# A change to a kernel

A Trainium2 kernel in raw Bass. Each change is traced through the code before it is run; then its result is given, and at the end why.

## The inputs

From the reference program:

~~~python
D_MODEL = 1024
BATCH = 1
SEQ = 1024
DEPTH = 1
DEC_BATCH = 1
DEC_SEQ = 32
PAST_LEN = 1024
CHUNK = 64
D_MIX = D_MODEL
RET_HEADS = 4
RET_DK = 128
RET_DV = 128
HG_HEADS = 4
HG_DK = 128
HG_DV = 128
RET_QK = RET_HEADS * RET_DK
RET_W = RET_HEADS * RET_DV
HG_QK = HG_HEADS * HG_DK
HG_W = HG_HEADS * HG_DV
IN_SIZES = (RET_QK, RET_QK, RET_W, RET_W, HG_QK, HG_QK, HG_W, HG_W)
D_IN = RET_QK * 2 + RET_W * 2 + HG_QK * 2 + HG_W * 2
N_GROUPS = 4
EXP_PER_GROUP = 4
N_EXPERTS = N_GROUPS * EXP_PER_GROUP
TOP_K = 2
D_EXPERT = 512
ROPE_BASE = 10000.0
EPS = 1e-6
kernel_name = "hymba_retention_hgrn2_hmoe_stream_step"
_drawn_inputs = setup_inputs
def setup_inputs(seed: int = 0) -> dict:
    key = jax.random.key(seed)
    ks = jax.random.split(key, 24)
    f32 = jnp.float32
    D = D_MODEL
    n = lambda k, shape, s: jax.random.normal(k, shape, f32) * s
    return {
        'x_prompt': n(ks[0], (BATCH, SEQ, D), 1.0),
        'x_sample': n(ks[1], (DEC_BATCH, DEC_SEQ, D), 1.0),
        'c_prompt': n(ks[2], (BATCH, D), 1.0),
        'c_sample': n(ks[3], (DEC_BATCH, D), 1.0),
        'state_ret': n(ks[4], (DEPTH, DEC_BATCH, RET_HEADS, RET_DK, RET_DV), 1.0),
        'state_hgrn': n(ks[5], (DEPTH, DEC_BATCH, HG_HEADS, HG_DK, HG_DV), 1.0),
        'W_ada': n(ks[6], (DEPTH, D, 6 * D), 0.5 * D ** -0.5),
        'b_ada': n(ks[7], (DEPTH, 6 * D), 0.02),
        'norm1_g': 1.0 + n(ks[8], (DEPTH, D), 0.02),
        'norm2_g': 1.0 + n(ks[9], (DEPTH, D), 0.02),
        'W_in': n(ks[10], (DEPTH, D, D_IN), D ** -0.5),
        'ret_norm_g': 1.0 + n(ks[11], (DEPTH, RET_W), 0.02),
        'hgrn_norm_g': 1.0 + n(ks[12], (DEPTH, HG_W), 0.02),
        'hgrn_lb_logits': n(ks[13], (DEPTH + 1, HG_QK), 0.5),
        'W_out': n(ks[14], (DEPTH, D_MIX, D), D_MIX ** -0.5),
        'W_router_group': n(ks[15], (DEPTH, D, N_GROUPS), D ** -0.5),
        'b_router_group': n(ks[16], (DEPTH, N_GROUPS), 0.01),
        'W_router_expert': n(ks[17], (DEPTH, D, N_EXPERTS), D ** -0.5),
        'b_router_expert': n(ks[18], (DEPTH, N_EXPERTS), 0.01),
        'W_gate_e': n(ks[19], (DEPTH, N_EXPERTS, D, D_EXPERT), D ** -0.5),
        'W_up_e': n(ks[20], (DEPTH, N_EXPERTS, D, D_EXPERT), D ** -0.5),
        'W_down_e': n(ks[21], (DEPTH, N_EXPERTS, D_EXPERT, D), D_EXPERT ** -0.5),
        'final_norm_g': 1.0 + n(ks[22], (D,), 0.02),
    }
def setup_inputs(seed=0):
    import zlib
    import numpy as np
    out = dict(_drawn_inputs(seed))
    spreads = {}
    factors = {'norm1_g': 2.866,
     'norm2_g': 5.837,
     'ret_norm_g': 8.0,
     'hgrn_norm_g': 8.0,
     'b_router_group': 8.0,
     'b_router_expert': 27.949,
     'final_norm_g': 7.836}
    for name, (base, spread) in spreads.items():
        noise = np.random.default_rng([zlib.crc32(name.encode()), seed]).standard_normal(out[name].shape)
        drawn = base * np.exp(spread * noise) if base else spread * noise
        out[name] = __import__('jax').numpy.asarray(drawn.astype(out[name].dtype))
    for name, factor in factors.items():
        out[name] = (out[name] * factor).astype(out[name].dtype)
    return out
~~~

## The kernel

This version passes the check below. Parts that the changes do not touch are left out, as marked.

~~~python
from contextlib import ExitStack
import numpy as np
import concourse.bass as bass
from concourse import mybir
F32 = mybir.dt.float32
F32R = mybir.dt.float32r
I32 = mybir.dt.int32
ALU = mybir.AluOpType
ACT = mybir.ActivationFunctionType
AX = mybir.AxisListType.X
P = 128
D = 1024
KD = D // P
# ... lines 14 to 16 left out
NTOK = SEQ + DEC
NP_T = SEQ // P
NT = NP_T + 1
# ... lines 20 to 22 left out
N_GROUPS = 4
PER_GROUP = 4
NE = N_GROUPS * PER_GROUP
F = 512
# ... lines 27 to 32 stand in the diff
W_OUT_AT = (4, 5, 0, 1, 2, 3, 4, 5)
UNIT_AT = (2560, 1536, 3584, 2048, 0, 512, 1024, 3072)
SLOTS = 2 * NTOK
ROWS = SLOTS + NT * P
PIECE = NTOK // 3
SCALE = float(np.float32(128.0) ** np.float32(-0.5))
LEVELS = (64, 32, 16, 8, 4, 2, 1)
SMALL = 5
# ... lines 41 to 47 stand in the diff
CONSTS = {**KEPT, **TABLES, **LATE}
N_KEPT, N_TABLES = sum(KEPT.values()), sum(TABLES.values())
AT = {name: at for part in (KEPT, TABLES, LATE) for name, at in zip(part, np.cumsum([0, *part.values()]).tolist())}
def width(i):
    return P if i < NP_T else DEC
def constants():
    f = np.float32
    c = {}
    c["ident"] = np.eye(P)
# ... lines 57 to 67 left out
    c["q_decay"] = np.broadcast_to(np.exp((j[None, None] + 1.0) * lg[None, :, None]), (P, HEADS, P))
    full, short = np.exp((P - 1.0 - j)[:, None] * lg), np.exp(np.maximum(DEC - 1.0 - j, 0)[:, None] * lg)
    c["k_decay"] = np.stack([full, short], -1) * SCALE
    c["s_decay"] = np.broadcast_to(np.stack([np.exp(P * lg), np.exp(DEC * lg)], -1), (P, HEADS, 2))
    m, l = np.arange(P)[:, None] % 32, np.arange(32)[None, :]
    masks = [(m // (2 * h) == l // (2 * h)) & (m % (2 * h) < h) & (l % (2 * h) >= h) for h in LEVELS[2:]]
    c["level_mask"] = np.stack([*masks, m == l], 1)
    m, l = np.arange(P)[:, None], np.arange(P)[None, :]
    c["own_block"] = m // 32 == l // 32
# ... lines 77 to 82 stand in the diff
    return np.concatenate([np.asarray(c[k], f).reshape(P, -1) for k in CONSTS], 1)
class Shared:
    def const(self, name, a=0, b=None):
        b = CONSTS[name] if b is None else b
        return (self.consts if name in KEPT else self.tables)[:, AT[name] + a:AT[name] + b]
def allocate(nc, ctx, phase):
    def sb(name, shape, dt=F32):
        return ctx.enter_context(nc.sbuf_tensor(f"{phase}_{name}", shape, dt))
    def ps(name, shape):
        return ctx.enter_context(nc.psum_tensor(f"{phase}_{name}", shape, F32))
    def sem(name):
        return ctx.enter_context(nc.semaphore(f"{phase}_{name}"))
    return sb, ps, sem
def carry(e, idle):
    e.sem_inc(idle, 1)
def f32(ap):
    return ap.bitcast(F32)
def phase_condition(nc, s):
    with ExitStack() as ctx:
        sb, ps, sem = allocate(nc, ctx, "condition")
        XB = 4
# ... lines 104 to 119 left out
        x_in = [sem(f"x_in{n}") for n in range(XB)]
        w_in = [sem(f"w_in{n}") for n in range(2)]
        c_silu, cols_t, cols_done = sem("c_silu"), sem("cols_t"), sem("cols_done")
        root_done, xn_done, xt_done = sem("root_done"), sem("xn_done"), sem("xt_done")
        xlow, xhigh = sem("xlow_copied"), sem("xhigh_copied")
        ada_done, ada_copied, mod_t, gain_done = sem("ada_done"), sem("ada_copied"), sem("mod_t"), sem("gain_done")
        h_done, hi_done, lo_done = sem("h_done"), sem("hi_done"), sem("lo_done")
# ... lines 127 to 130 left out
        ident = s.const("ident")
# ... lines 132 to 134 left out
        def _(sp):
            def x_tile(i):
                if i >= XB:
                    sp.wait_ge(xt_done, i - XB + 1)
                src = a["x_prompt"][0, i * P:(i + 1) * P, :] if i < NP_T else a["x_sample"][0]
                sp.dma_start(xt[0:width(i), i % XB, :], src).then_inc(x_in[i % XB], 16)
# ... lines 141 to 149 left out
            sp.dma_start(ident, a["consts"][:, AT["ident"]:AT["ident"] + P]).then_inc(const_in, 16)
            split = [(0, 8, a["c_prompt"][0]), (8, 16, a["c_sample"][0]), (16, 32, a["b_ada"][0, 0:2 * D]),
# ... lines 152 to 154 left out
            for lo, hi, src in split:
                sp.dma_start(rows[lo:hi, :], src.rearrange("(k p) -> k p", p=P)).then_inc(rows_in, 16)
# ... lines 157 to 173 left out
        def _(act):
            def copy_low(i):
                w = width(i)
                act.wait_ge(xt_done, i + 1)
                act.activation(h32[:, 0:4, i * P:i * P + w], ps_x[2 * (i % 2)][:, :, 0:w], ACT.Copy).then_inc(xlow, 1)
            def shifted(k, step):
                act.activation(h32[:, k, 0:SEQ], h32[:, k, 0:SEQ], ACT.Identity, scale=gain[:, k, 0:1],
                               bias=mod_col[:, k, 0:1]).then_inc(hi_done, 1)
                act.wait_ge(hi_done, step)
            def high(k):
                act.activation(s.h_hi[:, k, 0:SEQ], h32[:, k, 0:SEQ], ACT.Copy).then_inc(hi_done, 1)
            def high_parts(g):
# ... lines 186 to 189 left out
                act.activation(s.h_hi[:, k:k + 4, SEQ:NTOK], s.h_sample[:, k:k + 4, :], ACT.Copy).then_inc(hi_done, 1)
# ... lines 191 to 202 left out
            for i in range(NT):
                w = width(i)
                act.wait_ge(x_in[i % XB], 16 * (i // XB + 1))
# ... lines 206 to 224 left out
        def _(pe):
# ... lines 226 to 234 left out
            def turn_x(i):
# ... lines 236 to 243 left out
                last.then_inc(xt_done, 1)
# ... lines 245 to 265 left out
            pe.transpose(ps_mod[:, 0:56], rows[:, :], ident[0:56, 0:56]).then_inc(cols_t, 1)
# ... lines 267 to 281 left out
        def _(dve):
# ... lines 283 to 373 left out
def phase_mixers(nc, s):
    R = HEADS
    with ExitStack() as ctx:
        sb, ps, sem = allocate(nc, ctx, "mixers")
        raw = s.raw.rearrange("p u (k n) -> p u k n", k=KD)
        w_hi = sb("w_hi", [P, KD, 4, P], F32R)
# ... lines 380 to 400 left out
        turned = sb("turned", [P, 3, P])
# ... lines 402 to 419 left out
        ps_o = ps("ps_o", [P, 4, P])
# ... lines 421 to 423 left out
        wide, ps_cum, ps_a = ps_lv[:, 256:384], ps_lv[:, 384:512], ps_tr[:, 3, :]
        lv = ps_lv[:, 0:(SMALL + 1) * 32].rearrange("p (s l) -> p s l", l=32)
        raw_in = [sem(f"raw_in{n}") for n in range(4)]
        hi_done, lo_done, t_done, t_read = sem("hi_done"), sem("lo_done"), sem("t_done"), sem("t_read")
# ... lines 428 to 452 left out
        ident = s.const("ident")
# ... lines 454 to 462 left out
        def _(sp):
# ... lines 464 to 509 left out
            def late_stores(g):
                val = lambda v: v if isinstance(v, int) else sp.snap(v)
                head, after, added = val(g * 1), val(g * 9 + (9 + PRIMED)), val(g * 1 + (1 + PRIMED))
# ... lines 513 to 548 left out
        def _(pool):
# ... lines 550 to 576 left out
        def _(act):
            def split(u, raws, before):
                act.wait_ge(raw_in[u % 4], raws + 16 * (u // 4 + 1))
                if before is not None:
                    act.wait_ge(*before)
                act.activation(high_of(u), raw[:, u % 4], ACT.Copy).then_inc(hi_done, 1)
# ... lines 583 to 738 left out
        def _(pe):
# ... lines 740 to 935 left out
        def _(dve):
            def split(u, units):
                dve.wait_ge(hi_done, units + (u + 1))
                dve.tensor_tensor(low_of(u), raw[:, u % 4], f32(high_of(u)), ALU.subtract).then_inc(lo_done, 1)
# ... lines 940 to 942 left out
            with dve.Fori(0, R) as g:
# ... lines 944 to 957 left out
                def queries(i):
# ... lines 959 to 963 left out
                    lo = 0 if w == P else 2
                    dve.tensor_tensor(q_in[:, b, 0:w], decay[:, 8, 0:w], q, ALU.mult)
                    dve.tensor_tensor(q_lv[:, lo:7, 0:w], decay[:, 1 + lo:8, 0:w],
                                      q.unsqueeze(1).broadcast_to([P, 7 - lo, w]), ALU.mult).then_inc(ql_done, 1)
# ... lines 968 to 983 left out
                def state(i):
# ... lines 985 to 997 left out
                    dve.scalar_tensor_tensor(out=st[:, 1, :], in0=st[:, 1, :], scalar=last_f[:, i % 2:i % 2 + 1],
                                             in1=ps_s[:, 1, :], op0=ALU.mult, op1=ALU.add).then_inc(s_done, 1)
                def gated(i):
# ... lines 1001 to 1017 left out
                def scored(i):
# ... lines 1019 to 1029 left out
                    if w < P:
                        dve.tensor_reduce(a_hg[0:w, b, 0:w], levels, AX, ALU.add).then_inc(ah_done, 1)
                    else:
                        dve.tensor_reduce(a_dg[:, b, :], levels, AX, ALU.add).then_inc(summed, 1)
# ... lines 1034 to 1042 left out
                def rotary(i):
# ... lines 1044 to 1054 left out
                    pair = lambda t, half: t[0:w].rearrange("p (c a) d -> p c a d", a=2)[:, :, half, :]
# ... lines 1056 to 1091 left out
def phase_output(nc, s):
    with ExitStack() as ctx:
        sb, ps, sem = allocate(nc, ctx, "output")
        raw = s.raw
        w_rest = sb("w_hi", [P, KD - (CHUNKS - RAW), D], F32R)
        w_hi = [(s.w_in_more[:, k] if k < CHUNKS - RAW else w_rest[:, k - (CHUNKS - RAW)]) for k in range(KD)]
# ... lines 1098 to 1112 left out
        ps_o = [ps(f"ps_o{b}", [P, 2, 512]) for b in range(2)]
        ps_t = ps("ps_t", [P, KD, P])
        ps_l = ps("ps_l", [P, 512])
        ps_r = ps("ps_r", [P, 512])
        raw_in = [sem(f"raw_in{n}") for n in range(2)]
        o_in, x_in = [sem(f"o_in{n}") for n in range(2)], [sem(f"x_in{n}") for n in range(2)]
        rows_in, route_in = sem("rows_in"), sem("route_in")
        hi_done, lo_done, ohi_done, olo_done = sem("hi_done"), sem("lo_done"), sem("ohi_done"), sem("olo_done")
        gain_done, mm_done, gated, added, h_stored = (sem("gain_done"), sem("mm_done"), sem("gated"), sem("added"),
                                                      sem("h_stored"))
        root_done, rstd_step, scaled, h2_done = (sem("root_done"), sem("rstd_step"), sem("scaled"),
                                                 sem("h2_done"))
# ... lines 1125 to 1135 stand in the diff
        one_g = sb("one_group", [P, 3, 4])
        one_e = sb("one_expert", [P, 2, 3, 4])
        col = sb("col", [P, 3])
        group_w = sb("group_w", [P, 3])
        top = sb("top", [P, 2, 3])
        by_expert = sb("by_expert", [P, 3, NE])
        chosen = sb("chosen", [P, 2, NT, NE])
        both = sb("both", [P, NT, NE])
# ... lines 1144 to 1156 stand in the diff
        extra = sb("extra", [P, NE])
        tiles = sb("tiles", [P, NE + 1])
        slot_f = sb("slot_f", [P, 2, NT])
        block = ctx.enter_context(nc.Block(no_gpsimd_drain=True))
# ... lines 1161 to 1166 stand in the diff
                w = width(i)
                if i >= 2:
                    sp.wait_ge(olo_done, i - 1)
                src = s.o_scr.rearrange("(k p) t -> p k t", p=P)[:, :, i * P:i * P + w]
                sp.dma_start(o_raw[:, i % 2, :, 0:w], src).then_inc(o_in[i % 2], 16)
            def x_tile(i):
# ... lines 1173 to 1175 left out
                sp.dma_start(x_old[0:width(i), i % 2, :], src).then_inc(x_in[i % 2], 16)
# ... lines 1177 to 1184 left out
            sp.dma_start(mod[0][:, 0:1], mod_row(0)[:, 0:1].broadcast_to([P, 1, D])).then_inc(x_in[0], 16)
            o_tile(2)
            sp.dma_start(mod[0][:, 1:3], mod_row(0)[:, 1:3].broadcast_to([P, 2, D])).then_inc(rows_in, 16)
            sp.dma_start(gain[:, :], a["norm2_g"].broadcast_to([P, D])).then_inc(rows_in, 16)
            x_tile(1)
            sp.wait_ge(lo_done, KD)
            sp.dma_start(mod[1][0:DEC], mod_row(1).broadcast_to([DEC, 3, D])).then_inc(rows_in, 16)
# ... lines 1192 to 1195 left out
            sp.dma_start(b_route[:, 0:4], a["b_router_group"].broadcast_to([P, 4])).then_inc(route_in, 16)
            sp.dma_start(b_route[:, 4:20], a["b_router_expert"].broadcast_to([P, NE])).then_inc(route_in, 16)
            sp.wait_ge(cleared, 1)
            sp.dma_start(s.list_scr.rearrange("(p n) o -> p (n o)", p=P), no_token[:, :]).then_inc(list_clear, 16)
            for i in range(NT):
# ... lines 1201 to 1206 left out
                sp.dma_start(s.h_scr[i * P:i * P + w, :], h2[0:w, i % 2, :]).then_inc(h_stored, 16)
# ... lines 1208 to 1213 left out
            sp.wait_ge(mm_done, 2 * NT)
            for c in range(RAW, CHUNKS):
                load_chunk(sp, s, 0, c, s.more[:, c - RAW], prefetched)
            sp.dma_start(s.x_scr, x_dec[:, :]).then_inc(h_stored, 16)
            sp.wait_ge(h_stored, 16 * NT + 16)
            sp.wait_ge(prefetched, 32 * CHUNKS)
        @block.gpsimd
        def _(pool):
            pool.memset(no_token[:, :], 0).then_inc(cleared, 1)
# ... lines 1223 to 1235 stand in the diff
            def o_high(i):
                w = width(i)
                act.wait_ge(o_in[i % 2], 16 * (i // 2 + 1))
                if i >= 2:
                    act.wait_ge(mm_done, 2 * (i - 1))
                act.activation(o_hi[:, i % 2, :, 0:w], o_raw[:, i % 2, :, 0:w], ACT.Copy).then_inc(ohi_done, 1)
            def turned(i):
# ... lines 1243 to 1247 left out
            def exponentials(group):
                lo, hi = GROUPS[group]
                for n in range(2):
                    act.wait_ge(less_max, 2 * group + n + 1)
                    act.activation(probs[:, n, 0:hi - lo], probs[:, n, 0:hi - lo], ACT.Exp).then_inc(exp_done, 1)
            for k in range(KD):
                if k >= 6:
                    act.wait_ge(raw_in[k - 6], 16)
                act.activation(w_hi[k], raw[:, W_OUT_AT[k]], ACT.Copy).then_inc(hi_done, 1)
                if k == 1:
                    o_high(0)
            for i in range(NT):
# ... lines 1260 to 1273 left out
                act.activation(rstd[0:w, i:i + 1], rstd[0:w, i:i + 1], ACT.Exp, scale=-0.5).then_inc(root_done, 1)
                for group, (_, end) in enumerate(GROUPS[:-1]):
                    if i == end:
# ... lines 1277 to 1282 stand in the diff
                w = width(i)
                pe.wait_ge(h2_done, i + 1)
                pe.wait_ge(t_read, i)
                for k in range(KD):
                    last = pe.transpose(ps_t[:, k, 0:w], h2[0:w, i % 2, k * P:(k + 1) * P], ident[0:w, 0:w])
                last.then_inc(t_done, 1)
            def score(i):
                w = width(i)
                pe.wait_ge(t_read, i + 1)
                pe.wait_ge(l_read, i)
# ... lines 1293 to 1296 left out
            def count(group):
                pe.wait_ge(both_done, group + 1)
                pe.wait_ge(slots_done, group + 1)
# ... lines 1300 to 1303 left out
                last.then_inc(counted, 1)
            for i in range(NT):
                w, b = width(i), i % 2
                pe.wait_ge(olo_done, i + 1)
                if i >= 2:
                    pe.wait_ge(gated, i - 1)
                order = [(c, k) for c in range(2) for k in range(KD)] if i else [(c, k) for k in range(KD) for c in range(2)]
                for c, k in order:
# ... lines 1312 to 1315 left out
                        hi, lo = o_hi[:, b, k, 0:w], o_lo[:, b, k, 0:w]
# ... lines 1317 to 1324 left out
                        if k == KD - 1:
                            last.then_inc(mm_done, 1)
# ... lines 1327 to 1329 left out
                    score(i - 1)
                for group, (_, end) in enumerate(GROUPS[:-1]):
                    if i == end + 1 == NT - 1:
# ... lines 1333 to 1342 stand in the diff
                w = width(i)
                dve.wait_ge(ohi_done, i + 1)
                dve.tensor_tensor(o_lo[:, i % 2, :, 0:w], o_raw[:, i % 2, :, 0:w], f32(o_hi[:, i % 2, :, 0:w]),
                                  ALU.subtract).then_inc(olo_done, 1)
            steps = [0]
            def then(ins):
                steps[0] += 1
                ins.then_inc(route, 1)
                dve.wait_ge(route, steps[0])
            def wide(t, n=4):
                return t.unsqueeze(2).broadcast_to([*t.shape, n])
# ... lines 1354 to 1361 left out
            def softmax(group, N, n, src):
                p, c = probs[:, n, 0:N], col[:, 0:N]
                then(dve.tensor_reduce(c, src, AX, ALU.max))
                dve.tensor_tensor(p, src, wide(c), ALU.subtract).then_inc(less_max, 1)
# ... lines 1366 to 1369 left out
            def add_bias(i):
                w = width(i)
                dve.wait_ge(l_done, i + 1)
                dve.tensor_tensor(logits[0:w, i, :], ps_l[0:w, 0:20], b_route[0:w, :], ALU.add).then_inc(l_read, 1)
            def choose(group):
                lo, hi = GROUPS[group]
                N, T = hi - lo, slice(lo, hi)
                dve.wait_ge(l_read, hi)
# ... lines 1378 to 1387 left out
                then(dve.scalar_tensor_tensor(out=p, in0=one_e[:, 0, 0:N], scalar=-2.0, in1=p,
                                              op0=ALU.mult, op1=ALU.add))
                pick(N, one_e[:, 1, 0:N], top[:, 1, 0:N], p)
                for c in range(2):
                    last = dve.tensor_tensor(view(chosen[:, c, T]), of_group,
                                             one_e[:, c, 0:N].unsqueeze(2).broadcast_to([P, N, 4, 4]), ALU.mult)
                then(last)
                if hi == NT:
                    for a_, b_ in ((DEC, 2 * DEC), (2 * DEC, P)):
# ... lines 1397 to 1402 stand in the diff
                        then(last)
                last.then_inc(both_done, 1)
                c = col[:, 0:N]
                then(dve.tensor_tensor(c, top[:, 0, 0:N], top[:, 1, 0:N], ALU.add))
                then(dve.reciprocal(c, c))
                then(dve.tensor_tensor(c, c, group_w[:, 0:N], ALU.mult))
                then(dve.tensor_tensor(s.weight[:, :, T], top[:, :, 0:N], c.unsqueeze(1).broadcast_to([P, 2, N]),
                                       ALU.mult))
            def enter(group):
                lo, hi = GROUPS[group]
                N, T = hi - lo, slice(lo, hi)
                def of_chosen(out, table):
# ... lines 1415 to 1428 stand in the diff
                row, b = NE * COLS, beyond[:, :, 0:N]
                then(dve.scalar_tensor_tensor(out=p1, in0=r, scalar=float(row), in1=p0, op0=ALU.mult, op1=ALU.add))
                dve.tensor_scalar(b, n_p, 1.0, float((REST - P) * row), ALU.min, ALU.mult)
                then(dve.scalar_tensor_tensor(out=p0, in0=n_p, scalar=float(1 - REST * row), in1=p1,
                                              op0=ALU.mult, op1=ALU.add))
                dve.tensor_tensor(entry[:, :, T], p0, b, ALU.add).then_inc(slots_done, 1)
            then(dve.memset(logits[:, :, :], 0.0))
            for t in (both, before, rank_of, chosen[:, 0], chosen[:, 1]):
                then(dve.memset(t[:, :, :], 0.0))
            dve.tensor_copy(token[:, :], s.const("token")).then_inc(slots_done, 1)
            for k in range(KD):
                dve.wait_ge(hi_done, k + 1)
                dve.tensor_tensor(w_lo[:, k], raw[:, W_OUT_AT[k]], f32(w_hi[k]), ALU.subtract).then_inc(lo_done, 1)
# ... lines 1442 to 1444 left out
            def norm_rows(q, rows):
                dve.wait_ge(rows_in, 48)
                dve.scalar_tensor_tensor(out=mod[q][0:rows, 2], in0=mod[q][0:rows, 2], scalar=1.0,
                                         in1=gain[0:rows, :], op0=ALU.add, op1=ALU.mult).then_inc(gain_done, 1)
                dve.wait_ge(gain_done, q + 1)
            for i in range(NT):
# ... lines 1451 to 1455 left out
                if i == 0:
                    dve.wait_ge(x_in[0], arrived)
                dve.wait_ge(mm_done, 2 * i + 2)
                dve.tensor_tensor(x_new, ps_o[b][0:w].rearrange("p c d -> p (c d)"), mod[q][0:w, 0],
                                  ALU.mult).then_inc(gated, 1)
                dve.wait_ge(gated, i + 1)
                dve.wait_ge(x_in[b], arrived)
                dve.tensor_tensor(x_new, x_new, x_old[0:w, b, :], ALU.add).then_inc(added, 1)
# ... lines 1464 to 1470 left out
                if i >= 2:
                    dve.wait_ge(t_done, i - 1)
                    dve.wait_ge(h_stored, 16 * (i - 1))
                dve.wait_ge(root_done, 3 * i + 3)
                seed = rstd[0:w, i:i + 1]
                dve.scalar_tensor_tensor(out=newton[0:w], in0=mean_sq[0:w, i:i + 1], scalar=s.eps[0:w, :], in1=seed,
                                         op0=ALU.add, op1=ALU.mult).then_inc(rstd_step, 1)
# ... lines 1478 to 1486 left out
                dve.tensor_tensor(h2[0:w, b, :], h2[0:w, b, :], mod[q][0:w, 1], ALU.add).then_inc(h2_done, 1)
# ... lines 1488 to 1491 left out
                for group, (_, end) in enumerate(GROUPS[:-1]):
                    if i == end + 1 == NT - 1:
                        enter(group)
                for group, (_, end) in enumerate(GROUPS[:-1]):
                    if i == end:
                        choose(group)
            add_bias(NT - 1)
# ... lines 1499 to 1505 stand in the diff
            then(dve.tensor_tensor(over[:, :, :], n_of[:, :].unsqueeze(2).broadcast_to([P, NE, COLS - 1]),
                                   s.const("limits").unsqueeze(1).broadcast_to([P, NE, COLS - 1]), ALU.is_gt))
            then(dve.tensor_reduce(extra[:, :], over[:, :, :], AX, ALU.add))
            then(dve.memset(tiles[:, 0:1], 0.0))
            then(dve.tensor_tensor_scan(tiles[:, 1:NE + 1], ones[:, 0:NE], extra[:, :], 0.0, ALU.mult, ALU.add))
# ... lines 1511 to 1522 stand in the diff
        sb, ps, sem = allocate(nc, ctx, "experts")
# ... lines 1524 to 1531 stand in the diff
        h_hi = sb("h_hi", [P, KF, P], F32R)
        h_lo = sb("h_lo", [P, KF, P], F32R)
        y = sb("y", [P, D])
# ... lines 1535 to 1540 left out
        ps_h = ps("ps_h", [P, 4, P])
        ps_y = ps("ps_y", [P, 2, 512])
        ps_r = ps("ps_rest", [P, 512])
        lists = sb("lists", [P, NE * COLS], I32)
# ... lines 1545 to 1551 stand in the diff
                                                    sem("rest_stored"))
        block = ctx.enter_context(nc.Block(no_gpsimd_drain=True))
        a = s.args
        ident = s.const("ident")
        def val(e, v):
            return v if isinstance(v, int) else e.snap(v)
        def plan(e, at, most):
            at = slice(at, at + 1) if isinstance(at, int) else bass.ds(at, 1)
            return e.value_load(s.plan[0:1, at], min_val=0, max_val=most)
        def rests(e, x):
            return plan(e, val(e, x + 32), COLS - 1), plan(e, val(e, x + 65), 2 * NTOK // REST)
        def experts(e, tile):
            with e.Fori(0, NE - 1) as x:
                tile(x)
# ... lines 1566 to 1574 stand in the diff
                    if c % 2 == 0:
                        split = sp.snap(x * PAIRS + (c // 2 + 1 - PAIRS))
                        turned = sp.snap(before * 4 + (PRIMED - 2 if c < 8 else PRIMED))
                        sp.wait_ge(lo_done, split)
                        carry(sp, idle)
                        sp.wait_ge(rest_pe, turned)
                        carry(sp, idle)
                    load_chunk(sp, s, sp.snap(x * 1), c, raw[c], raw_in[c // 2])
            turned = sp.snap(plan(sp, 64 + NE, 2 * NTOK // REST) * 4 + PRIMED)
            sp.wait_ge(lo_done, NE * PAIRS)
            sp.wait_ge(rest_pe, turned)
            carry(sp, idle)
            sp.dma_start(raw[2 * EARLY], s.mod_scr[0:1, 3 * D:4 * D].broadcast_to([P, D])).then_inc(raw_in[EARLY], 16)
            sp.dma_start(raw[2 * EARLY + 1], a["final_norm_g"].unsqueeze(0).broadcast_to([P, D])).then_inc(raw_in[EARLY], 16)
        @block.gpsimd
        def _(pool):
            for semaphore in (y_done, hid_done, rest_pe, rest_act):
                pool.sem_inc(semaphore, PRIMED)
            pool.wait_ge(lists_in, 16)
            def gather(column, rows, n):
                pool.tensor_copy(index[0:rows, :], lists[0:rows, column]).then_inc(index_done, 1)
                pool.wait_ge(index_done, n)
                if not isinstance(n, int):
                    carry(pool, idle)
                pool.indirect_dma_start(out=x_rows[0:rows, :], out_offset=None, in_=s.h_scr[:, :],
                                        in_offset=bass.IndirectOffsetOnAxis(ap=index[0:rows, 0:1], axis=0))\
                    .then_inc(x_in, 16)
            def gather_rests(x, first):
                m = plan(pool, val(pool, x + 32), COLS - 1)
                before = plan(pool, val(pool, x + 64), 2 * NTOK // REST)
                with pool.If(m > 0):
                    with pool.Fori(0, m) as j:
                        pool.wait_ge(xt_done, 1 if first else val(pool, x))
# ... lines 1608 to 1615 stand in the diff
                    return
                after = pool.snap(x + 1)
                gather_rests(after, False)
                turned = plan(pool, pool.snap(x + 66), 2 * NTOK // REST)
# ... lines 1620 to 1626 stand in the diff
            pool.wait_ge(rest_stored, all_rests)
            carry(pool, idle)
            pool.wait_ge(y_stored, 16 * (NE + 1))
            for i in range(EARLY):
                w = width(i)
                for c in range(2):
                    pool.indirect_dma_start(out=raw[2 * i + c][0:w, :], out_offset=None, in_=s.y_scr[0:SLOTS, :],
                                            in_offset=bass.IndirectOffsetOnAxis(ap=s.slot[0:w, c, i:i + 1], axis=0))\
                        .then_inc(s.row_sets[SET_OF[i]], 16)
        @block.scalar
        def _(act):
            def split(x, p):
                if isinstance(x, int):
                    act.wait_ge(raw_in[p], 64)
                else:
                    act.wait_ge(raw_in[p], act.snap(x * 64 + 64))
                    act.wait_ge(used, act.snap(x * CH + (2 * p + 2 - CH)))
                act.activation(w_hi[:, 2 * p:2 * p + 2], raw_pair[p], ACT.Copy).then_inc(hi_done, 1)
            def x_high(x):
                act.wait_ge(xt_done, val(act, x + 1))
                for n in range(2):
                    act.activation(x_hi[:, 4 * n:4 * n + 4, :], ps_x[n][:, :, :], ACT.Copy).then_inc(xhi_done, 1)
# ... lines 1649 to 1651 left out
            def rest_in(r):
                rest_step(r, 1)
                act.activation(rest_x.rearrange("p k t -> p (k t)"),
                               ps_x[0].rearrange("p k t -> p (k t)")[:, 0:KD * REST], ACT.Copy).then_inc(rest_act, 1)
# ... lines 1656 to 1658 left out
            def rest_turned(r):
                rest_step(r, 3)
                act.activation(rest_h[:, :], ps_x[1][:, 0, :], ACT.Copy).then_inc(rest_act, 1)
            def rest_out(x, r, j):
                first = plan(act, x, 2 * NTOK)
# ... lines 1664 to 1667 left out
                act.activation(rest_y[:, :], ps_r[:, 256:512], ACT.Copy).then_inc(rest_act, 1)
# ... lines 1669 to 1682 left out
            def tile(x):
                last = isinstance(x, int)
                after = None if last else act.snap(x + 1)
                def pair(p):
                    if not last:
                        split(after, p)
                def silu(n):
                    act.wait_ge(used, val(act, x * CH + 4 * (n + 1)))
# ... lines 1691 to 1714 left out
                if not last:
                    x_high(after)
                pair(4)
                start = plan(act, x, 2 * NTOK)
                row = act.snap(start, min_val=0, max_val=SLOTS)
                act.wait_ge(used, val(act, x * CH + CH))
                act.wait_ge(y_stored, val(act, x * 16 + 16))
                act.activation(y[:, :], ps_y.rearrange("p m n -> p (m n)"), ACT.Copy).then_inc(y_done, 1)
                pair(5)
                act.wait_ge(y_done, val(act, x + (1 + PRIMED)))
# ... lines 1725 to 1742 stand in the diff
        def _(dve):
            def split(x, p):
                dve.wait_ge(hi_done, val(dve, x * PAIRS + (p + 1)))
                dve.tensor_tensor(w_lo[:, 2 * p:2 * p + 2], raw_pair[p], f32(w_hi[:, 2 * p:2 * p + 2]),
                                  ALU.subtract).then_inc(lo_done, 1)
            def x_low(x):
                for n in range(2):
                    dve.wait_ge(xhi_done, val(dve, x * 2 + (n + 1)))
                    last = dve.tensor_tensor(x_lo[:, 4 * n:4 * n + 4, :], ps_x[n][:, :, :],
                                             f32(x_hi[:, 4 * n:4 * n + 4, :]), ALU.subtract)
                last.then_inc(xlo_done, 1)
            def rest_product(x):
                m = plan(dve, val(dve, x + 32), COLS - 1)
                before = plan(dve, val(dve, x + 64), 2 * NTOK // REST)
                with dve.If(m > 0):
                    with dve.Fori(0, m) as j:
                        dve.wait_ge(rest_act, dve.snap((before + j) * 4 + (PRIMED + 2)))
# ... lines 1760 to 1762 left out
            def tile(x):
                last = isinstance(x, int)
                after = None if last else dve.snap(x + 1)
                def pair(p):
# ... lines 1767 to 1778 left out
                pair(1)
                product(1)
                pair(2)
                if not last:
                    rest_product(after)
                h_low(1)
                if not last:
                    x_low(after)
# ... lines 1787 to 1795 stand in the diff
                split(0, p)
            experts(dve, tile)
        @block.tensor
        def _(pe):
            def turn_x(arrived, x):
                pe.wait_ge(x_in, arrived)
                if not isinstance(x, int):
                    pe.wait_ge(xlo_done, x)
                for k in range(KD):
                    last = pe.transpose(ps_x[k // 4][:, k % 4, :], x_rows[:, k * P:(k + 1) * P], ident)
                last.then_inc(xt_done, 1)
            def rest_in(x, r):
                pe.wait_ge(x_in, pe.snap(r * 16 + 16) if isinstance(x, int) else pe.snap((r + x) * 16))
# ... lines 1809 to 1826 left out
            def rest_turn(r):
                pe.wait_ge(rest_dve, r)
                carry(pe, idle)
                pe.transpose(ps_x[1][:, 0, :], rest_hid[:, :], ident).then_inc(rest_pe, 1)
# ... lines 1831 to 1853 left out
            with pe.If(m > 0):
                pe.wait_ge(xlo_done, 1)
                rest_in(0, pe.snap(none + 1))
            rest_front(0, m, none)
            def tile(x):
# ... lines 1859 to 1861 left out
                after = None if last_expert else pe.snap(x + 1)
# ... lines 1863 to 1867 left out
                pe.wait_ge(xlo_done, val(pe, x + 1))
# ... lines 1869 to 1914 left out
def phase_combine(nc, s):
    with ExitStack() as ctx:
        sb, ps, sem = allocate(nc, ctx, "combine")
# ... lines 1918 to 1931 left out
        ident = s.const("ident")
# ... lines 1933 to 1940 left out
        def _(sp):
            sp.dma_start(gate_s[:, :], s.mod_scr[1:2, 3 * D:4 * D].broadcast_to([DEC, D])).then_inc(rows_in, 16)
# ... lines 1943 to 1950 left out
        def _(pool):
# ... lines 1952 to 1959 left out
        def _(act):
            for i in range(DIRECT):
                wait_rows(act, i)
                act.activation(part[:, i], y(i, 0), ACT.Copy, scale=s.weight[:, 0, i:i + 1]).then_inc(first_done, 1)
# ... lines 1964 to 1980 left out
        def _(pe):
# ... lines 1982 to 1993 left out
        def _(dve):
# ... lines 1995 to 2002 left out
            for i in range(NT):
# ... lines 2004 to 2007 left out
                if i < DIRECT:
                    dve.wait_ge(first_done, 1 + i * (NT - DIRECT + 1))
                    dve.scalar_tensor_tensor(out=total, in0=y(i, 1), scalar=s.weight[0:w, 1, i:i + 1], in1=total,
                                             op0=ALU.mult, op1=ALU.add).then_inc(added, 1)
                    dve.wait_ge(added, STEPS * i + 1)
                else:
                    dve.wait_ge(mixed, i - DIRECT + 1)
                    dve.sem_inc(added, 1)
# ... lines 2016 to 2018 left out
                dve.tensor_tensor(x_at(i), x_at(i), part[0:w, b], ALU.add).then_inc(added, 1)
# ... lines 2020 to 2022 left out
def build(nc, args, outs):
    s = Shared()
    s.args, s.outs = args, outs
    with ExitStack() as ctx:
        sb, ps, sem = allocate(nc, ctx, "all")
# ... lines 2028 to 2031 left out
        s.h_scr = nc.dram_tensor("h_scratch", [NTOK, D], F32).ap()
        s.list_scr = nc.dram_tensor("list_scratch", [P * NE * COLS, 1], I32).ap()
        s.x_scr = nc.dram_tensor("x_scratch", [DEC, D], F32).ap()
        s.y_scr = nc.dram_tensor("y_scratch", [ROWS, D], F32).ap()
        s.slot = sb("slot", [P, 2, NT], I32)
        s.weight = sb("weight", [P, 2, NT])
        s.plan = sb("plan", [1, 96], I32)
        s.raw = sb("raw", [P, RAW, D])
        with ExitStack() as ctx2:
            sb2, ps2, _ = allocate(nc, ctx2, "early")
# ... lines 2042 to 2047 left out
            s.h_sample = sb2("h_sample", [P, KD, DEC])
            s.w0_hi = sb2("w0_hi", [P, KD, P], F32R)
            s.w0_lo = sb2("w0_lo", [P, KD, P], F32R)
            s.ps_p = [ps2(f"ps_proj{n}", [P, 512]) for n in range(2)]
            s.ps_d = ps2("ps_d", [P, 4, P])
            phase_condition(nc, s)
            phase_mixers(nc, s)
        s.x_mid = sb("x_mid", [P, NP_T, D])
# ... lines 2056 to 2061 stand in the diff
        s.slots = [part(c, 1)[:, 0] for c in range(CHUNKS)]
        s.slot_pairs = [part(c, 2) for c in range(0, CHUNKS, 2)]
        s.slot_in = [sem(f"slot_in{n}") for n in range(CHUNKS // 2)]
        s.row_sets = [sem(f"row_set{n}") for n in range(SET_OF[-1] + 1)]
# ... lines 2066 to 2087 left out
~~~

## The check

Each version is built for the chip and then run in the instruction-level simulator with its race detector on. The run must end, and the outputs must be finite and agree with the reference within bounds. A version can fail by a data race, a semaphore race, a deadlock, NaN or inf, wrong values, a read of memory that it has not written, or a refusal by the build. The simulator fills memory that was never written with NaN and refuses most reads of bytes that still belong to an earlier tile.

## Change 1, to the kernel above

~~~diff
--- before.py
+++ after.py
@@ -27,6 +27,7 @@
 KF = F // P
 CHUNKS = 12
 RAW = 6
+READY = 5
 EARLY = 0
 SET_OF = (0, 1, 2, 3, 3, 3, 4, 4, 4)
 GROUPS = ((0, 2), (2, 4), (4, 7), (7, NT))
@@ -41,7 +42,7 @@
 REST = DEC
 COLS = 1 + (NTOK - P) // REST
 PRIMED = 4
-KEPT = dict(ident=P, ones=P, tri=P, iota=NE, limits=COLS - 1, place=NE, token=NT)
+KEPT = dict(ident=P, ones=P, tri=P, places=P, iota=NE, limits=COLS - 1, place=NE, token=NT)
 TABLES = dict(cos=NT * 64, sin=NT * 64, ret_decay=HEADS * P, q_decay=HEADS * P, level_mask=(SMALL + 1) * 32, own_block=P,
               k_decay=2 * HEADS, s_decay=2 * HEADS)
 LATE = dict(steps=(len(LEVELS) + 2) * P)
@@ -77,6 +78,7 @@
     between = lambda ref: ((m > ref) & (m <= l)) | ((m > l) & (m <= ref))
     c["steps"] = np.stack([m > l, *(between(l // (2 * h) * (2 * h) + h - 1) for h in LEVELS), m <= l], 1)
     c["iota"] = np.broadcast_to(np.arange(NE), (P, NE))
+    c["places"] = np.broadcast_to(np.arange(P), (P, P))
     c["place"] = np.broadcast_to(np.arange(NE) * COLS, (P, NE))
     c["token"] = np.arange(NT)[None, :] * P + np.arange(P)[:, None]
     c["limits"] = np.broadcast_to(P + REST * np.arange(COLS - 1.0), (P, COLS - 1))
@@ -1125,11 +1127,10 @@
         t_done, t_read, l_done, l_read = sem("t_done"), sem("t_read"), sem("l_done"), sem("l_read")
         cleared, list_clear = sem("cleared"), sem("list_clear")
         route, exp_done, both_done, counted = sem("route"), sem("exp_done"), sem("both_done"), sem("counted")
-        less_max, slots_done, scattered, prefetched = (sem("less_max"), sem("slots_done"), sem("scattered"),
-                                                       sem("prefetched"))
+        less_max, slots_done, prefetched = sem("less_max"), sem("slots_done"), sem("prefetched")
         no_token = sb("no_token", [P, NE * COLS], I32)
         x_dec = sb("x_dec", [DEC, D])
-        token = sb("token", [P, NT], I32)
+        token, entry = s.token, s.entry
         logits = sb("logits", [P, NT, N_GROUPS + NE])
         probs = sb("probs", [P, 2, 3, 4])
         eq4 = sb("eq4", [P, 3, 4])
@@ -1144,13 +1145,14 @@
         before = sb("before", [P, NT + 1, NE])
         rank_of = sb("rank_of", [P, NT, NE])
         prod = sb("prod", [P, 2, 3, NE])
-        rank = sb("rank", [P, 2, 3])
+        rank = sb("rank", [P, 2, NT])
         past = sb("past", [P, 2, 3, COLS - 1])
         n_past = sb("n_past", [P, 2, 3])
         beyond = sb("beyond", [P, 2, 3])
         place = sb("place", [P, 2, 2, 3])
-        entry = sb("entry", [P, 2, NT], I32)
-        all_prod = sb("all_prod", [P, NT, NE])
+        all_prod = sb("all_prod", [P, 2 * NT, NE])
+        at_place = sb("at_place", [P, NT, P])
+        id_first = sb("id_first", [P, NT])
         n_of = sb("n_of", [P, NE])
         first = sb("first", [P, NE + 1])
         over = sb("over", [P, NE, COLS - 1])
@@ -1161,6 +1163,7 @@
         a = s.args
         ident = s.const("ident")
         x_at = lambda i: s.x_mid[:, i, :] if i < NP_T else x_dec[:, :]
+        n_tokens, first_list = ps_o[1][:, 0, 0:NE], ps_o[1][:, 1, 0:1]
         @block.sync
         def _(sp):
             def o_tile(i):
@@ -1223,13 +1226,18 @@
             pool.wait_ge(list_clear, 16)
             for n, (lo, hi) in enumerate(GROUPS):
                 pool.wait_ge(slots_done, n + 2)
+                if hi == NT:
+                    pool.wait_ge(h_stored, 16 * NT + 16)
+                    pool.indirect_dma_start(out=s.x_rows[:, :], out_offset=None, in_=s.h_scr[:, :],
+                                            in_offset=bass.IndirectOffsetOnAxis(ap=s.index[:, 0:1], axis=0))\
+                        .then_inc(s.x_in, 16)
+                    pool.wait_ge(slots_done, n + 3)
                 for i in range(lo, hi):
                     w = width(i)
                     for c in range(2):
                         at = bass.IndirectOffsetOnAxis(ap=entry[0:w, c, i:i + 1], axis=0)
                         pool.indirect_dma_start(out=s.list_scr[:, :], out_offset=at, in_=token[0:w, i:i + 1],
-                                                in_offset=None).then_inc(scattered, 16)
-            pool.wait_ge(scattered, 16 * 2 * NT)
+                                                in_offset=None).then_inc(s.scattered, 16)
         @block.scalar
         def _(act):
             act.preload_act_table_set("natural_log_exp_and_others")
@@ -1277,6 +1285,12 @@
                         exponentials(group)
             turned(NT - 1)
             exponentials(len(GROUPS) - 1)
+            act.preload_act_table_set("silu_and_others")
+            act.wait_ge(mm_done, 2 * NT)
+            act.wait_ge(prefetched, 32 * CHUNKS)
+            for p in range(READY):
+                pair = raw[:, 2 * p:2 * p + 2] if 2 * p < RAW else s.more[:, 2 * p - RAW:2 * p - RAW + 2]
+                act.activation(s.first_hi[:, 2 * p:2 * p + 2], pair, ACT.Copy)
         @block.tensor
         def _(pe):
             def to_logits(i):
@@ -1333,10 +1347,18 @@
                         count(group)
             to_logits(NT - 1)
             score(NT - 1)
+            def list_first(lo, hi):
+                for i in range(lo, hi):
+                    last = pe.matmul(first_list, at_place[:, i, :], id_first[:, i:i + 1], start=(i == 0), stop=(i == NT - 1))
+                return last
+            begun = GROUPS[-1][0]
+            pe.wait_ge(gated, NT)
+            pe.wait_ge(slots_done, len(GROUPS))
+            list_first(0, begun)
             count(len(GROUPS) - 1)
-            pe.wait_ge(l_read, NT)
-            pe.matmul(ps_l[:, 0:NE], s.const("ones"), before[:, NT, :], start=True, stop=True)\
-              .then_inc(counted, 1)
+            pe.matmul(n_tokens, s.const("ones"), before[:, NT, :], start=True, stop=True).then_inc(counted, 1)
+            pe.wait_ge(both_done, len(GROUPS) + 1)
+            list_first(begun, NT).then_inc(counted, 1)
         @block.vector
         def _(dve):
             def o_low(i):
@@ -1397,6 +1419,7 @@
                         last = dve.memset(chosen[a_:b_, :, NT - 1, :], 0.0)
                     then(last)
                 then(dve.tensor_tensor(both[:, T], chosen[:, 0, T], chosen[:, 1, T], ALU.add))
+                dve.tensor_tensor(id_first[:, T], both[:, T, 0], s.const("token", lo, hi), ALU.mult)
                 for i in range(lo, hi):
                     last = dve.tensor_tensor(before[:, i + 1, :], before[:, i, :], both[:, i, :], ALU.add)
                     if i + 1 < hi:
@@ -1415,14 +1438,21 @@
                     for c in range(2):
                         last = dve.tensor_tensor(prod[:, c, 0:N], chosen[:, c, T], table, ALU.mult)
                     then(last)
-                    then(dve.tensor_reduce(out[:, :, 0:N], prod[:, :, 0:N], AX, ALU.add))
-                of_chosen(place[:, 0], s.const("place").unsqueeze(1).broadcast_to([P, N, NE]))
+                    then(dve.tensor_reduce(out, prod[:, :, 0:N], AX, ALU.add))
+                of_chosen(place[:, 0, :, 0:N], s.const("place").unsqueeze(1).broadcast_to([P, N, NE]))
                 dve.wait_ge(counted, group + 1)
                 then(dve.tensor_copy(rank_of[:, T, :], ps_r[:, lo * NE:hi * NE].rearrange("p (t e) -> p t e", e=NE)))
-                of_chosen(rank, rank_of[:, T])
-                r, n_p, p0, p1 = rank[:, :, 0:N], n_past[:, :, 0:N], place[:, 0, :, 0:N], place[:, 1, :, 0:N]
+                one = dve.tensor_tensor(at_place[:, T, :], s.const("places").unsqueeze(1).broadcast_to([P, N, P]),
+                                        rank_of[:, T, 0:1].broadcast_to([P, N, P]), ALU.is_equal)
+                if hi == NT:
+                    one.then_inc(both_done, 1)
+                of_chosen(rank[:, :, T], rank_of[:, T])
+                if hi == NT:
+                    dve.wait_ge(counted, len(GROUPS) + 2)
+                    dve.tensor_copy(s.index[:, :], first_list).then_inc(slots_done, 1)
+                r, n_p, p0, p1 = rank[:, :, T], n_past[:, :, 0:N], place[:, 0, :, 0:N], place[:, 1, :, 0:N]
                 for c in range(2):
-                    last = dve.tensor_tensor(past[:, c, 0:N], wide(rank[:, c, 0:N], COLS - 1),
+                    last = dve.tensor_tensor(past[:, c, 0:N], wide(rank[:, c, T], COLS - 1),
                                              s.const("limits").unsqueeze(1).broadcast_to([P, N, COLS - 1]), ALU.is_ge)
                 then(last)
                 then(dve.tensor_reduce(n_p, past[:, :, 0:N], AX, ALU.add))
@@ -1499,7 +1529,7 @@
             choose(len(GROUPS) - 1)
             enter(len(GROUPS) - 1)
             dve.wait_ge(counted, len(GROUPS) + 1)
-            then(dve.tensor_copy(n_of[:, :], ps_l[:, 0:NE]))
+            then(dve.tensor_copy(n_of[:, :], n_tokens))
             ones = s.const("ones")
             then(dve.memset(first[:, 0:1], 0.0))
             then(dve.tensor_tensor_scan(first[:, 1:NE + 1], ones[:, 0:NE], n_of[:, :], 0.0, ALU.mult, ALU.add))
@@ -1511,12 +1541,10 @@
             then(dve.tensor_copy(s.plan[:, 0:NE + 1], first[0:1, :]))
             then(dve.tensor_copy(s.plan[:, 32:32 + NE], extra[0:1, :]))
             then(dve.tensor_copy(s.plan[:, 64:64 + NE + 1], tiles[0:1, :]))
-            then(dve.tensor_tensor(both[:, :, :], rank_of[:, :, :], first[:, 0:NE].unsqueeze(1).broadcast_to([P, NT, NE]),
-                                   ALU.add))
-            for c in range(2):
-                then(dve.tensor_tensor(all_prod[:, :, :], both[:, :, :], chosen[:, c], ALU.mult))
-                then(dve.tensor_reduce(slot_f[:, c, :], all_prod[:, :, :], AX, ALU.add))
-            dve.tensor_copy(s.slot[:, :, :], slot_f[:, :, :])
+            then(dve.tensor_tensor(all_prod[:, :, :], chosen.rearrange("p c t e -> p (c t) e"),
+                                   first[:, 0:NE].unsqueeze(1).broadcast_to([P, 2 * NT, NE]), ALU.mult))
+            then(dve.tensor_reduce(slot_f.rearrange("p c t -> p (c t)"), all_prod[:, :, :], AX, ALU.add))
+            dve.tensor_tensor(s.slot[:, :, :], slot_f[:, :, :], rank[:, :, :], ALU.add)
 def phase_experts(nc, s):
     CH = CHUNKS
     with ExitStack() as ctx:
@@ -1524,8 +1552,8 @@
         PAIRS = CH // 2
         raw, raw_pair, raw_in = s.slots, s.slot_pairs, s.slot_in
         w_hi = sb("w_hi", [P, CH, D], F32R)
+        x_rows = sb("x_rows", [P, D])
         w_lo = sb("w_lo", [P, CH, D], F32R)
-        x_rows = sb("x_rows", [P, D])
         x_hi = sb("x_hi", [P, KD, P], F32R)
         x_lo = sb("x_lo", [P, KD, P], F32R)
         hid = sb("hid", [P, 2, 256])
@@ -1545,7 +1573,7 @@
         index = sb("index", [P, 1], I32)
         lists_in, index_done = sem("lists_in"), sem("index_done")
         hi_done, lo_done, used = sem("hi_done"), sem("lo_done"), sem("used")
-        x_in, xt_done, xhi_done, xlo_done = sem("x_in"), sem("xt_done"), sem("xhi_done"), sem("xlo_done")
+        x_in, xt_done, xhi_done, xlo_done = s.x_in, sem("xt_done"), sem("xhi_done"), sem("xlo_done")
         act_done, hid_done, ht_done = sem("act_done"), sem("hid_done"), sem("ht_done")
         y_done, y_stored, idle = sem("y_done"), sem("y_stored"), sem("idle")
         rest_pe, rest_act, rest_dve, rest_stored = (sem("rest_pe"), sem("rest_act"), sem("rest_dve"),
@@ -1566,9 +1594,10 @@
             tile(NE - 1)
         @block.sync
         def _(sp):
-            sp.dma_start(lists[:, :], s.list_scr.rearrange("(p n) o -> p (n o)", p=P)).then_inc(lists_in, 16)
             for n in range(CH // 2):
                 sp.sem_inc(raw_in[n], 64)
+            sp.wait_ge(s.scattered, 16 * 2 * NT)
+            sp.dma_start(lists[:, :], s.list_scr.rearrange("(p n) o -> p (n o)", p=P)).then_inc(lists_in, 16)
             with sp.Fori(1, NE) as x:
                 before = plan(sp, sp.snap(x + 64), 2 * NTOK // REST)
                 for c in range(CH):
@@ -1608,8 +1637,7 @@
                         pool.wait_ge(rest_pe, pool.snap((before + j) * 4 + (PRIMED - 3)))
                         carry(pool, idle)
                         gather(bass.ds(pool.snap(j + x * COLS + 1), 1), REST,
-                               pool.snap(before + j + (2 if first else x + 1)))
-            gather(slice(0, 1), P, 1)
+                               pool.snap(before + j + (1 if first else x)))
             gather_rests(0, True)
             def tile(x):
                 if isinstance(x, int):
@@ -1620,7 +1648,7 @@
                 pool.wait_ge(xt_done, after)
                 pool.wait_ge(rest_pe, pool.snap(turned * 4 + (PRIMED - 3)))
                 carry(pool, idle)
-                gather(bass.ds(pool.snap(after * COLS), 1), P, pool.snap(turned + after + 1))
+                gather(bass.ds(pool.snap(after * COLS), 1), P, pool.snap(turned + after))
             experts(pool, tile)
             total = plan(pool, 64 + NE, 2 * NTOK // REST)
             all_rests = pool.snap(total * 16 + 16)
@@ -1725,18 +1753,16 @@
                 act.wait_ge(rest_stored, act.snap(end * 16 + 16))
                 carry(act, idle)
                 act.dma_start(s.y_scr[bass.ds(row, P), :], y[:, :]).then_inc(y_stored, 16)
-            act.preload_act_table_set("silu_and_others")
+            act.sem_inc(hi_done, READY)
             act.sem_inc(rest_stored, 16)
             act.dma_start(s.y_scr[SLOTS:SLOTS + P, 0:P], ident).then_inc(y_stored, 16)
-            for p in range(3):
-                split(0, p)
             x_high(0)
             m = plan(act, 32, COLS - 1)
             none = act.snap(m * 0)
             with act.If(m > 0):
                 rest_in(act.snap(none + 1))
             rest_front(0, m, none)
-            for p in range(3, PAIRS):
+            for p in range(READY, PAIRS):
                 split(0, p)
             experts(act, tile)
         @block.vector
@@ -1787,9 +1813,9 @@
                 pair(3)
                 pair(4)
                 pair(5)
-            for p in range(2):
-                split(0, p)
+            split(0, 0)
             x_low(0)
+            split(0, 1)
             split(0, 2)
             rest_product(0)
             for p in range(3, PAIRS):
@@ -2056,6 +2082,14 @@
         with nc.sbuf_tensor("output_w_hi_in_more", [P, CHUNKS - RAW, D], F32R) as s.w_in_more:
             pass
         s.more = sb("raw_more", [P, CHUNKS - RAW, D])
+        s.token, s.entry = sb("token_of", [P, NT], I32), sb("entry", [P, 2, NT], I32)
+        s.index = sb("first_index", [P, 1], I32)
+        s.x_in, s.scattered = sem("x_in"), sem("scattered")
+        with ExitStack() as ctx2:
+            sb2, _, _ = allocate(nc, ctx2, "first")
+            s.first_hi = sb2("w_hi", [P, 2 * READY, D], F32R)
+            sb2("other_w_hi", [P, CHUNKS - 2 * READY, D])
+            s.x_rows = sb2("x_rows", [P, D])
         phase_output(nc, s)
         more = s.more
         part = lambda c, n: s.raw[:, c:c + n] if c < RAW else more[:, c - RAW:c - RAW + n]
~~~

### Trace

1. The diff in order.
 - Constants: READY = 5. KEPT gains `places` ([P,P], 512 B per partition).
 - Output allocations: `token` and `entry` become `s.` tensors, `rank` becomes [P,2,NT], `all_prod` doubles, and `at_place` (4608 B) and `id_first` are new. `n_tokens` and `first_list` are views of the two banks of `ps_o[1]`.
 - Pool, output: a gather into `s.x_rows` through `s.index`; the scatters increment `s.scattered`; the closing wait is removed.
 - ACT, output: five pair copies into `s.first_hi`, and the silu preload.
 - PE, output: `list_first` in two parts; the token count moves out of `ps_l`.
 - DVE, output: `id_first`, `at_place`, `s.index` and a new slot sum.
 - Experts: x_rows placed second; `s.x_in`; sp waits on `s.scattered`; the first gather is removed; `hi_done` gets +READY; the DVE split order changes.
 - build: overlay names `first_hi` and `s.x_rows`.

2. Overlay addresses. After `s.index`, the closed scope lays out first_hi 10·4 KiB = 40, the other 2·4 = 8, then x_rows at 48–52 KiB. Experts allocates `w_hi` CH·D·4 = 48 KiB first, then `x_rows`, so both names meet the same bytes and dtypes. This needs no persistent SBUF tensor added after phase_output; the printed lines there add only views and semaphores, and lines 2066–2087 are left out. The bytes are written through the first names by ACT and the gather before the experts names read them.

3. Does first_hi hit live output buffers? `w_rest` is 2·4 = 8 KiB at the same base. Lines 1098–1112 are left out; a [P,KD,D] `w_lo` of 32 KiB next would end at exactly 40. The ACT copies run after `exponentials(3)`, hence after `choose(3)` began, and after `act.wait_ge(mm_done, 2 * NT)`, so matmul readers of w_hi and w_lo are finished. The sources are loaded: `act.wait_ge(prefetched, 32 * CHUNKS)`. Pairs: p=0 raw 0:2, p=2 raw 4:6, p=3 more 0:2, p=4 more 2:4. In bounds.

4. Does x_rows at 48–52 KiB hit live bytes? The gather is issued after `h_stored >= 16*NT+16` = 160: nine h2 stores plus the x_scr store, which sp issues after mm_done 18. Every tile's o, x and h2 work precedes that. Only late routing tensors would still be live, and the printed ones are allocated after the large buffers. The same wait orders all of h_scr before the gather's read.

5. slots_done by hand: token copy 1; enter(0) 2; enter(1) 3; enter(2) 4; in enter(3) the index copy gives 5 and entry 6. Pool at n=3 waits 5, gathers, then waits n+3 = 6 and scatters. PE waits len(GROUPS) = 4 before `list_first(0, 7)`, so at_place and id_first for tiles 0–6 are written: each precedes that group's entry write with several `then` waits between.

6. Could PE and DVE wait in a ring at the end? PE: gated 9, slots_done 4, tiles 0–6, count(3) (both_done 4, counted 4), n_tokens (counted 5), both_done 5, tiles 7–8 (counted 6). DVE: choose(3) gives both_done 4, waits counted 4, at_place raises both_done to 5, rank, waits counted 6, index. Each wait is fed by an earlier instruction on the other side. `dve.wait_ge(counted, len(GROUPS) + 1)` later is 5, already passed. No ring.

7. The removed `pe.wait_ge(l_read, NT)` guarded ps_l, which n_tokens no longer uses. `before[:, NT]` is ordered by both_done 4, whose increment sits on the last add.

8. PSUM. ps_o[1] last holds tile 7 (tile 8 uses b=0), and gated 9 says DVE has read it. n_tokens is in bank 0 and first_list in bank 1. The list group stays open across count(3) in ps_r and the n_tokens start. The Trainium skill says a start clears bits only in its own 2 KiB bank over the written quadrants, so the open sum survives. Start is only at i=0, stop at i=8. DVE reads both banks after counted 6, so there is no collision.

9. Values. out[m] = Σ token·member·(rank == m). Non-members have id_first 0; chosen rows 32–127 of tile 8 are memset to 0. Missing places give 0, as `no_token` did. Token 1055 is exact in fp32. All nine at_place tiles are written on 128 rows before PE reads them. The index copy converts fp32 PSUM to int32 in SBUF, legal on VectorE.

10. slot = Σ chosen·first + rank. Previously Σ chosen·(rank_of + first), and rank is Σ chosen·rank_of, so it is equal. rank now keeps all tiles; T slices 0:2, 2:4, 4:7, 7:9 cover NT = 9. The [P,18,NE] product matches `all_prod`; `both` is no longer overwritten. slot_f is followed by `then`, so the final add reads it settled.

11. Scatters outlive the phase: 18·16 = 288 = the new sp wait before the lists load. Their sources `s.token` and `s.entry`, and the gather's `s.index`, are outer tensors, not reused. The pool's wait for lists_in still precedes any use of `lists`.

12. index_done. First rest of expert 0: n = 0+0+1 = 1. Main gather of expert 1: rests through expert 1 plus 1. Rests of expert x: before + j + x, since mains 1..x−1 precede plus one. The last, expert 15: all rests + 15. Correct. x_in: the early gather gives 16 for turn_x; rest 1 waits 32. A rest gather waits xt_done 1, so no later increment can meet the first wait.

13. hi_done: +5, then split(0,5) gives 6, then 12 per next expert; DVE waits p+1. The missing raw_in waits at 64: expert 1 waits 128, i.e. sp's 64 plus four DMAs of 16, all required. sp overwrites raw pair p only at lo_done p+1, i.e. after DVE's split of p; ACT's read of it lies before the block boundary.

14. DVE order split 0, x_low, 1, 2, rest: x_low needs x_high, fed by xt_done and x_in from the early gather, and ACT reaches x_high with no split before it. lo_done still rises in pair order. split(0,5) comes on ACT after its rest work, and DVE's rest_product precedes it, so there is no new ring. Silu tables load after the last Exp, and Copy is in every set.

15. Space: output grows by about 6 KiB; the total cannot be formed, since lines 1098–1112 are left out. This is a remaining risk.

16. Weighing: no fault found. The riskiest access is the early gather into x_rows over output buffers, closed by `pool.wait_ge(h_stored, 16 * NT + 16)` and, for the reader, by `pe.wait_ge(x_in, arrived)`. Residual doubt is SBUF space and the unseen allocation order. The version is expected to pass.

Verdict before the run: it passes the check (chance of passing: 77 in 100).

### Result

The version read memory that it had not written, or went out of bounds.

~~~text
RuntimeError: Attempt to read data for sbuf tensor experts_w_hi (id: 121) accessed memory that's potentially conflicting with
  - first_w_hi (line 92, 
~~~

## Trying a fix

The message, cut after `line 92,`, reports a read through `experts_w_hi` (id 121) of bytes that still belong to `first_w_hi`. Line 92 belongs to `first_w_hi`. ACT writes chunks 0–9 through `s.first_hi`; then `act.sem_inc(hi_done, READY)` replaces the five writes through the experts name. The first printed reader is `split(0, 0)` on DVE. Equal addresses and a proper wait do not hand the bytes to another name, which step 2 assumed. In x_rows too the two names differ: the gather writes `s.x_rows`, and `turn_x` reads the experts tensor. The repair is to use one tensor for writing and reading. Names of a closed scope stay usable, as `s.w_in_more` shows, so `first_hi` gets all CHUNKS chunks and the experts names become aliases, their allocations kept as reservations.

~~~diff
--- before.py
+++ after.py
@@ -1552,6 +1552,7 @@
         PAIRS = CH // 2
         raw, raw_pair, raw_in = s.slots, s.slot_pairs, s.slot_in
-        w_hi = sb("w_hi", [P, CH, D], F32R)
-        x_rows = sb("x_rows", [P, D])
+        sb("w_hi", [P, CH, D], F32R)
+        sb("x_rows", [P, D])
+        w_hi, x_rows = s.first_hi, s.x_rows
         w_lo = sb("w_lo", [P, CH, D], F32R)
         x_hi = sb("x_hi", [P, KD, P], F32R)
@@ -2088,6 +2089,5 @@
         with ExitStack() as ctx2:
             sb2, _, _ = allocate(nc, ctx2, "first")
-            s.first_hi = sb2("w_hi", [P, 2 * READY, D], F32R)
-            sb2("other_w_hi", [P, CHUNKS - 2 * READY, D])
+            s.first_hi = sb2("w_hi", [P, CHUNKS, D], F32R)
             s.x_rows = sb2("x_rows", [P, D])
         phase_output(nc, s)
~~~

Every write and read of the split weights and gathered rows now goes through one name. The overlay still takes 40 + 8 = 48 KiB and then 4 KiB, and the reservations keep `w_lo` after them, so no space is added. No wait or count changes. The remaining risk is a later fault that this refusal hid, in the early gather, its index or the counts; a different base from left-out allocations is less likely. Passing is favoured. Chance of passing: 77 in 100.

The patched version passed the check.

The run confirms that the check accepts both overlays once each has one tensor name (not run on a chip). The patch adds no wait. It moves no address if lines 2066–2087, which are left out, place no SBUF tensor before `phase_experts`; then the program does the same as before and only the check is quieted. Nothing of the change is given up. Neither alias was tested alone, so the run does not show that x_rows would have been refused too.

## Why change 1 failed

The rule that decides the case is ownership: the simulator refuses most reads of bytes under another tensor than the one that last wrote them, whatever the address and the order. It comes from the check's statement and the message. Before the change, ScalarE's `split(0, p)` wrote every pair of the experts' `w_hi` itself, and the pool's first gather wrote the experts' `x_rows`, so writer and reader always shared a tensor. By the code, a chip would find the intended values if the two allocations coincide, and in that case only the checker objects (not run).

The trace in hindsight. What step 2 states of addresses and order agrees with the printed lines; its fault is to take that as enough. It saw the pair and closed it with "so both names meet the same bytes and dtypes", then noted that the bytes are "written through the first names by ACT and the gather before the experts names read them". That sentence describes the fault itself. Asking which write of pair 0 through the experts' own `w_hi` precedes DVE's `split(0, 0)` gives none, and the same question for the rows that `turn_x` reads gives none either.

Step 16 therefore closed the riskiest access by order alone. The semaphore counts in steps 5, 6, 11 and 12 agree with the printed lines. Step 13 has a slip in "then 12 per next expert": `hi_done` rises by PAIRS = 6 for each expert and stands at 12 after expert 1; the slip has no part in the failure. Nor has a gap in step 4: "Every tile's o, x and h2 work precedes that" does not follow from the `h_stored` count alone, since PE's transposes read `h2` of tile 8 without raising it; the pool's wait for `slots_done` 5 before the gather covers them.

To carry over. When a change fills a buffer in an earlier phase through an overlaid allocation, check that the readers use the same tensor object as the writer; for most reads, equal addresses and a semaphore order do not satisfy this simulator.
